# Rescheduling the last column sums of the second modulation gate between the two feed-forward stages

A Trainium2 kernel in Tile, reviewed for correctness before it was run.

## The reference

~~~python
import jax, jax.numpy as jnp
from jax import lax
import numpy as np
D_MODEL = 2048
BATCH = 1
SEQ = 512
DEPTH = 1
D_MIX = D_MODEL
D_CONV = D_MIX // 2
CONV_WIDTH = 3
N_HEADS = 8
HEAD_DIM = 128
D_ATTN = N_HEADS * HEAD_DIM
N_KV_HEADS = 2
GQA_GROUP = N_HEADS // N_KV_HEADS
D_KV = N_KV_HEADS * HEAD_DIM
N_BRANCH = 3
CMP_LEN = 32
CMP_STRIDE = 16
CMP_HIDDEN = 256
SLC_LEN = 64
N_SLC = 16
WINDOW = 512
Q_BLOCK = 128
ROPE_THETA = 10000.0
D_FF = 4 * D_MODEL
EPS = 1e-6
FORCE_BONUS = 1e4
D_IN = 3 * D_CONV + D_ATTN + 2 * N_BRANCH * D_KV + N_BRANCH * N_HEADS
kernel_name = "hybrid_shortconv_nsa_adaln_block"
def rms_norm(x, g):
    xf = x.astype(jnp.float32)
    y = xf * lax.rsqrt(jnp.mean(xf * xf, axis=-1, keepdims=True) + EPS)
    return (y * g.astype(jnp.float32)).astype(x.dtype)
def modulate(h, shift, scale):
    return h * (1 + scale[:, None, :]) + shift[:, None, :]
def rope_tables(seq):
    inv = ROPE_THETA ** (-jnp.arange(0, HEAD_DIM, 2, dtype=jnp.float32) / HEAD_DIM)
    ang = jnp.arange(seq, dtype=jnp.float32)[:, None] * inv[None, :]
    return jnp.cos(ang), jnp.sin(ang)
def apply_rope(x, cos, sin):
    xf = x.astype(jnp.float32)
    x1, x2 = jnp.split(xf, 2, axis=-1)
    c = cos[:, None, :]
    s = sin[:, None, :]
    return jnp.concatenate([x1 * c - x2 * s, x2 * c + x1 * s], axis=-1).astype(x.dtype)
def masked_softmax(s, mask):
    s = jnp.where(mask, s, jnp.finfo(jnp.float32).min)
    p = jax.nn.softmax(s, axis=-1)
    return jnp.where(mask, p, 0.0)
def split_points():
    sizes = [D_CONV, D_CONV, D_CONV, D_ATTN] + [D_KV] * (2 * N_BRANCH) + [N_BRANCH * N_HEADS]
    return [int(v) for v in np.cumsum(sizes)[:-1]]
def short_conv_mixer(u_b, u_c, u_h, conv_w, conv_b):
    v = u_c * u_h
    S = v.shape[1]
    vp = jnp.pad(v, ((0, 0), (CONV_WIDTH - 1, 0), (0, 0)))
    z = conv_b + sum(conv_w[k] * vp[:, k:k + S] for k in range(CONV_WIDTH))
    return u_b * z
def compress(kv, pe, w1, w2):
    S = kv.shape[2]
    n_cmp = (S - CMP_LEN) // CMP_STRIDE + 1
    idx = jnp.arange(n_cmp)[:, None] * CMP_STRIDE + jnp.arange(CMP_LEN)[None, :]
    blocks = kv[:, :, idx, :] + pe
    flat = blocks.reshape(blocks.shape[:3] + (CMP_LEN * HEAD_DIM,))
    return jax.nn.gelu(flat @ w1) @ w2
def nsa_attention(q, k_cmp, v_cmp, k_slc, v_slc, k_win, v_win, gates):
    B, _, S, _ = q.shape
    n_cmp = k_cmp.shape[2]
    n_slc = S // SLC_LEN
    top = min(N_SLC, n_slc)
    n_qb = S // Q_BLOCK
    scale = HEAD_DIM ** -0.5
    cmp_end = jnp.arange(n_cmp) * CMP_STRIDE + CMP_LEN - 1
    ci = jnp.arange(n_cmp)[:, None]
    sj = jnp.arange(n_slc)[None, :]
    cmp_to_slc = ((ci * CMP_STRIDE <= sj * SLC_LEN + SLC_LEN - 1)
                  & (ci * CMP_STRIDE + CMP_LEN - 1 >= sj * SLC_LEN)).astype(jnp.float32)
    k_blocks = k_slc.reshape(B, N_KV_HEADS, n_slc, SLC_LEN, HEAD_DIM)
    v_blocks = v_slc.reshape(B, N_KV_HEADS, n_slc, SLC_LEN, HEAD_DIM)
    pad = ((0, 0), (0, 0), (WINDOW, 0), (0, 0))
    k_wp = jnp.pad(k_win, pad)
    v_wp = jnp.pad(v_win, pad)
    bi = jnp.arange(B)[:, None, None, None]
    gi = jnp.arange(N_KV_HEADS)[None, :, None, None]
    blk_ids = jnp.arange(n_slc)[None, :]
    in_blk = jnp.arange(SLC_LEN)
    def one_block(qb):
        qs = qb * Q_BLOCK
        t = qs + jnp.arange(Q_BLOCK)
        qbk = lax.dynamic_slice_in_dim(q, qs, Q_BLOCK, axis=2).reshape(
            B, N_KV_HEADS, GQA_GROUP, Q_BLOCK, HEAD_DIM)
        s = jnp.einsum('bgrqd,bgnd->bgrqn', qbk, k_cmp).astype(jnp.float32) * scale
        p_cmp = masked_softmax(s, cmp_end[None, :] <= t[:, None])
        o_cmp = jnp.einsum('bgrqn,bgnd->bgrqd', p_cmp.astype(v_cmp.dtype), v_cmp)
        imp = jnp.einsum('bgrqn,nj->bgqj', p_cmp, cmp_to_slc)
        cur = (t // SLC_LEN)[:, None]
        valid = blk_ids * SLC_LEN <= t[:, None]
        forced = (blk_ids == 0) | (blk_ids == cur) | (blk_ids == cur - 1)
        score = jnp.where(valid, imp + jnp.where(forced, FORCE_BONUS, 0.0), -1.0)
        _, sel = lax.top_k(score, top)
        k_sel = k_blocks[bi, gi, sel].reshape(B, N_KV_HEADS, Q_BLOCK, top * SLC_LEN, HEAD_DIM)
        v_sel = v_blocks[bi, gi, sel].reshape(B, N_KV_HEADS, Q_BLOCK, top * SLC_LEN, HEAD_DIM)
        pos = (sel[..., None] * SLC_LEN + in_blk).reshape(B, N_KV_HEADS, Q_BLOCK, top * SLC_LEN)
        s = jnp.einsum('bgrqd,bgqkd->bgrqk', qbk, k_sel).astype(jnp.float32) * scale
        p = masked_softmax(s, (pos <= t[:, None])[:, :, None])
        o_slc = jnp.einsum('bgrqk,bgqkd->bgrqd', p.astype(v_sel.dtype), v_sel)
        kw = lax.dynamic_slice_in_dim(k_wp, qs, WINDOW + Q_BLOCK, axis=2)
        vw = lax.dynamic_slice_in_dim(v_wp, qs, WINDOW + Q_BLOCK, axis=2)
        kpos = (qs - WINDOW + jnp.arange(WINDOW + Q_BLOCK))[None, :]
        wmask = (kpos >= 0) & (kpos <= t[:, None]) & (kpos > t[:, None] - WINDOW)
        s = jnp.einsum('bgrqd,bgkd->bgrqk', qbk, kw).astype(jnp.float32) * scale
        p = masked_softmax(s, wmask)
        o_win = jnp.einsum('bgrqk,bgkd->bgrqd', p.astype(vw.dtype), vw)
        g = lax.dynamic_slice_in_dim(gates, qs, Q_BLOCK, axis=1).reshape(
            B, Q_BLOCK, N_KV_HEADS, GQA_GROUP, N_BRANCH).transpose(0, 2, 3, 1, 4)
        return g[..., 0:1] * o_cmp + g[..., 1:2] * o_slc + g[..., 2:3] * o_win
    out = lax.map(one_block, jnp.arange(n_qb))
    return out.transpose(1, 0, 4, 2, 3, 5).reshape(B, S, D_ATTN)
def setup_inputs(seed: int = 0) -> dict:
    key = jax.random.key(seed)
    ks = jax.random.split(key, 24)
    f32 = jnp.float32
    def nrm(k, shape, s):
        return jax.random.normal(k, shape, f32) * s
    L = DEPTH
    return {
        "x": nrm(ks[0], (BATCH, SEQ, D_MODEL), 1.0),
        "c": nrm(ks[1], (BATCH, D_MODEL), 1.0),
        "w_ada": nrm(ks[2], (L, D_MODEL, 6 * D_MODEL), 0.5 * D_MODEL ** -0.5),
        "b_ada": nrm(ks[3], (L, 6 * D_MODEL), 0.02),
        "norm1_g": 1.0 + nrm(ks[4], (L, D_MODEL), 0.02),
        "w_in": nrm(ks[5], (L, D_MODEL, D_IN), D_MODEL ** -0.5),
        "conv_w": nrm(ks[6], (L, CONV_WIDTH, D_CONV), CONV_WIDTH ** -0.5),
        "conv_b": nrm(ks[7], (L, D_CONV), 0.02),
        "cmp_pe_k": nrm(ks[8], (L, CMP_LEN, HEAD_DIM), 0.1),
        "cmp_pe_v": nrm(ks[9], (L, CMP_LEN, HEAD_DIM), 0.1),
        "cmp_w1_k": nrm(ks[10], (L, CMP_LEN * HEAD_DIM, CMP_HIDDEN), (CMP_LEN * HEAD_DIM) ** -0.5),
        "cmp_w2_k": nrm(ks[11], (L, CMP_HIDDEN, HEAD_DIM), CMP_HIDDEN ** -0.5),
        "cmp_w1_v": nrm(ks[12], (L, CMP_LEN * HEAD_DIM, CMP_HIDDEN), (CMP_LEN * HEAD_DIM) ** -0.5),
        "cmp_w2_v": nrm(ks[13], (L, CMP_HIDDEN, HEAD_DIM), CMP_HIDDEN ** -0.5),
        "gnorm_conv_g": 1.0 + nrm(ks[14], (L, D_CONV), 0.02),
        "gnorm_attn_g": 1.0 + nrm(ks[15], (L, D_ATTN), 0.02),
        "w_out": nrm(ks[16], (L, D_MIX, D_MODEL), D_MIX ** -0.5),
        "norm2_g": 1.0 + nrm(ks[17], (L, D_MODEL), 0.02),
        "w_ff1": nrm(ks[18], (L, D_MODEL, D_FF), D_MODEL ** -0.5),
        "w_ff2": nrm(ks[19], (L, D_FF, D_MODEL), D_FF ** -0.5),
        "normf_g": 1.0 + nrm(ks[20], (D_MODEL,), 0.02),
    }
def reference(x, c, w_ada, b_ada, norm1_g, w_in, conv_w, conv_b, cmp_pe_k, cmp_pe_v,
              cmp_w1_k, cmp_w2_k, cmp_w1_v, cmp_w2_v, gnorm_conv_g, gnorm_attn_g,
              w_out, norm2_g, w_ff1, w_ff2, normf_g):
    B, S, _ = x.shape
    cos, sin = rope_tables(S)
    mod_all = jnp.einsum('bd,ldm->lbm', jax.nn.silu(c), w_ada) + b_ada[:, None, :]
    cuts = split_points()
    def kv_heads(t, rope):
        t = t.reshape(B, S, N_KV_HEADS, HEAD_DIM)
        if rope:
            t = apply_rope(t, cos, sin)
        return t.transpose(0, 2, 1, 3)
    for l in range(DEPTH):
        sh1, sc1, g1, sh2, sc2, g2 = jnp.split(mod_all[l], 6, axis=-1)
        h = modulate(rms_norm(x, norm1_g[l]), sh1, sc1)
        u = h @ w_in[l]
        u_b, u_c, u_h, q, kc, vc, ksl, vsl, kwn, vwn, gl = jnp.split(u, cuts, axis=-1)
        y_conv = short_conv_mixer(u_b, u_c, u_h, conv_w[l], conv_b[l])
        q = apply_rope(q.reshape(B, S, N_HEADS, HEAD_DIM), cos, sin).transpose(0, 2, 1, 3)
        k_cmp = compress(kv_heads(kc, True), cmp_pe_k[l], cmp_w1_k[l], cmp_w2_k[l])
        v_cmp = compress(kv_heads(vc, False), cmp_pe_v[l], cmp_w1_v[l], cmp_w2_v[l])
        gates = jax.nn.sigmoid(gl.astype(jnp.float32)).astype(x.dtype).reshape(
            B, S, N_HEADS, N_BRANCH)
        y_attn = nsa_attention(q, k_cmp, v_cmp, kv_heads(ksl, True), kv_heads(vsl, False),
                               kv_heads(kwn, True), kv_heads(vwn, False), gates)
        mixed = jnp.concatenate([rms_norm(y_conv, gnorm_conv_g[l]),
                                 rms_norm(y_attn, gnorm_attn_g[l])], axis=-1)
        x = x + g1[:, None, :] * (mixed @ w_out[l])
        h = modulate(rms_norm(x, norm2_g[l]), sh2, sc2)
        x = x + g2[:, None, :] * (jnp.square(jax.nn.relu(h @ w_ff1[l])) @ w_ff2[l])
    return rms_norm(x, normf_g)
_drawn_inputs = setup_inputs
def setup_inputs(seed=0):
    import zlib
    import numpy as np
    out = dict(_drawn_inputs(seed))
    spreads = {}
    factors = {'norm1_g': 7.133,
     'conv_b': 191.53,
     'cmp_pe_k': 8.0,
     'cmp_pe_v': 13.234,
     'gnorm_conv_g': 112.316,
     'gnorm_attn_g': 109.901,
     'norm2_g': 18.091,
     'normf_g': 24.011}
    for name, (base, spread) in spreads.items():
        noise = np.random.default_rng([zlib.crc32(name.encode()), seed]).standard_normal(out[name].shape)
        drawn = base * np.exp(spread * noise) if base else spread * noise
        out[name] = __import__('jax').numpy.asarray(drawn.astype(out[name].dtype))
    for name, factor in factors.items():
        out[name] = (out[name] * factor).astype(out[name].dtype)
    return out
~~~

## The kernel before

This version passed the check below.

Parts that the change does not touch are left out, as marked.

~~~python
import math
from itertools import cycle
from contextlib import ExitStack
import concourse.bass as bass
import concourse.tile as tile
from concourse import mybir
from concourse._compat import with_exitstack
F32 = mybir.dt.float32
F32R = mybir.dt.float32r
BF16 = mybir.dt.bfloat16
AF = mybir.ActivationFunctionType
OP = mybir.AluOpType
AX = mybir.AxisListType
P = 128
T = 512
D = 2048
NK = D // P
HD = 128
NG = 2
NR = 4
NQ = T // P
NCMP = (T - 32) // 16 + 1
EPS = 1e-6
NEG = -1e30
SCALE = HD ** -0.5
BLOB = 1072
SLOT = 1024
NMAIN = 29
NSIDE = 7
NWA = 8
NBANK = 6
NLATE = 14
NGATE = 8
NWARM = 3
SLACK = 4.0
MARGIN = 6.0
FAST = 378e3
V_BADA, V_N1, V_CW, V_CB, V_GC, V_GA, V_N2, V_NF, V_C, V_ID, V_END = \
    0, 96, 112, 136, 144, 152, 160, 176, 192, 208, 336
C_COS, C_SIN, C_MASK, C_CMASK, C_ROW, C_END = 0, 512, 1024, 1152, 1280, 1281
M_SH1, M_SC1, M_G1, M_SH2, M_SC2, M_G2 = range(6)
W_A, W_F, W_V = 64, 128, 134
def weave(ap, m):
    names = " ".join("xyz"[:len(ap.shape) - 2])
    return ap.rearrange(f"p {names} (a b i) -> p {names} a i b", b=2, i=m)
def plainly(ap, m):
    names = " ".join("xyz"[:len(ap.shape) - 2])
    return ap.rearrange(f"p {names} (a i b) -> p {names} a i b", b=2, i=m)
def by_block(ap, pattern="p (r b i) -> p r i b"):
    return ap.rearrange(pattern, b=2, i=W_A)
class Order:
    RATE = 340e3
# ... lines 53 to 87 left out
    def price(self, eng, op, out, ins, kw):
# ... lines 89 to 96 left out
        if eng == "scalar":
            aps = len(ins) - 1
            more = 0.1 if kw.get("accum_out") is not None else 0.0
            return (0.18 if n < 16 else 0.09 + 0.00084 * n + (0.09 * max(0, aps) if not more else 0.19)), 0.16
# ... lines 101 to 109 left out
    def record(self, eng, op, real, args, kw):
# ... lines 111 to 114 left out
        x = Order.Node()
        x.i, x.eng, x.call = len(self.nodes), eng, (lambda: real(*args, **kw))
        x.cost, x.lag = self.price(eng, op, outs[0], ins, kw)
        x.size = outs[0].nbytes() if "dma" in op else 0
        x.loose, x.preds, x.succs, x.born = self.loose, set(), [], []
        x.lane, x.slack, x.due, x.margin = self.lane, self.slack, self.due, self.margin
        fn = args[2] if len(args) > 2 and eng == "scalar" else None
        x.table = 1 if fn in (AF.Tanh, AF.Exp) else 2 if fn == AF.Sqrt else 0
        read = {ap.name for ap in ins}
        for ap in outs + ins:
# ... lines 125 to 127 left out
            if name not in self.seen:
# ... lines 129 to 132 left out
                elif ap.space != bass.MemoryType.DRAM and name not in read and name not in self.outer:
# ... lines 134 to 136 left out
                    else:
                        ring = self.rings.setdefault(tag, [])
                        ring.append(name)
                        if len(ring) > bufs:
                            x.preds.update(self.seen[ring[-bufs - 1]])
            self.seen[name].append(x.i)
# ... lines 143 to 160 left out
    def emit(self):
# ... lines 162 to 180 left out
        for _, i in sorted(best[1]):
            ins = self.tc.keep_in_program_order(nodes[i].call())
            if nodes[i].born:
                if prev is not None:
                    self.tc.add_manual_dep(
# ... lines 186 to 189 left out
    def plan(self, ideal, t, fixed):
        nodes = self.nodes
        ends = {}
        for name, by in self.seen.items():
            for i in set(by):
                ends.setdefault(i, []).append(name)
        users = {name: len(set(v)) for name, v in self.seen.items()}
        mine = sorted((n for x in nodes for n in x.born), key=lambda n: int(n.rsplit("_", 1)[1]))
        rank = {n: k for k, n in enumerate(mine)}
# ... lines 199 to 208 left out
        for lane in lanes.values():
            lane.reverse()
        slots = sorted([0.0] * (self.count - len(self.outer)))
        given = []
        while slots and len(given) < len(mine):
            given.append(slots.pop(0))
        for x in nodes:
            x.left, x.ready = len(x.preds), 0.0
            if not x.left and (x.eng != "tensor" or x.loose):
                ready[x.eng].append(x)
        out = []
        while len(out) < len(nodes):
            best = None
            for e in free:
# ... lines 223 to 227 left out
                for x, k, q in c:
                    at = max(free[e], x.ready + x.slack, wire - 2.0 if x.size else 0.0)
                    if x.born:
                        last = max(rank[n] for n in x.born)
                        if last >= len(given):
                            continue
                        at = max(at, given[last])
# ... lines 235 to 262 left out
            for n in ends.get(x.i, ()):
                users[n] -= 1
                if not users[n] and (n in rank or n in self.outer) and n not in self.kept:
                    if len(given) < len(mine):
                        given.append(max([end] + given[-1:]))
            for s in x.succs:
# ... lines 269 to 276 left out
def hybrid_layer(ctx: ExitStack, tc: tile.TileContext, a, out):
    nc = tc.nc
    PSUM = bass.MemoryType.PSUM
    consts = ctx.enter_context(tc.tile_pool(name="consts", bufs=1))
    small = ctx.enter_context(tc.tile_pool(name="small", bufs=4))
    mainp = ctx.enter_context(tc.tile_pool(name="mainp", bufs=NMAIN))
    dram = ctx.enter_context(tc.tile_pool(name="dram", bufs=1, space=bass.MemoryType.DRAM))
    front = ExitStack()
    attc = front.enter_context(tc.tile_pool(name="attc", bufs=1))
    stage = front.enter_context(tc.tile_pool(name="stage", bufs=2))
    def slot(dtype=F32, name="m"):
        return mainp.tile([P, SLOT], dtype, name=name, tag="m")
# ... lines 289 to 294 left out
    ts = [small.tile([P, T], F32, name="t", tag="t", bufs=5) for _ in range(5)]
    scr, temps = ts[0].bitcast(BF16), cycle(ts[1:])
    accums = cycle([small.tile([P, T], F32, name="sacc", tag="acc2k", bufs=2) for _ in range(2)])
    wraw = cycle([stage.tile([P, BLOB + 16], F32, name="raw", bufs=3) for _ in range(3)])
    whl = cycle([[stage.tile([P, BLOB + 16], F32R, name=n) for n in ("wh", "wl")] for _ in range(2)])
    accs = cycle([small.tile([P, 2], F32, name="acc") for _ in range(4)])
    def temp(shape=(P, T), dtype=F32, name=None):
        t = next(temps)[:, :math.prod(shape[1:])].bitcast(dtype)
        if len(shape) == 4:
            return t.rearrange("p (a b c) -> p a b c", b=shape[2], c=shape[3])
        return t if len(shape) == 2 else t.rearrange("p (a b) -> p a b", b=shape[2])
    def accum(name=None):
        return next(accums)
# ... lines 308 to 340 left out
    vec = consts.tile([P, V_END], F32, name="vec")
# ... lines 342 to 349 left out
    attc_cst = attc.tile([P, 320], F32, name="cst")
# ... lines 351 to 356 left out
    ones = consts.tile([P, P], F32, name="ones")
    nc.vector.memset(ones, 1.0)
    eps = consts.tile([P, 1], F32, name="eps")
    nc.vector.memset(eps, EPS)
    mod = consts.tile([P, 96], F32, name="mod")
    aff = consts.tile([P, 2 * NK], F32, name="aff")
    cs = [pair(name="cs") for _ in range(2)]
    sc = small.tile([P, NK], F32, name="sc", bufs=1)
# ... lines 365 to 369 left out
    nc.scalar.activation(small.tile([P, 1], F32, name="junk", bufs=1), th[:, 0:1], AF.Sqrt, scale=0.0, bias=eps)
# ... lines 371 to 398 left out
    def row_bcast(bank, total, width, dst):
        n = total.shape[-1]
        rs = small.tile([P, NQ], F32, name="rs", bufs=3)[:, :n]
# ... lines 402 to 422 left out
    side = proj.enter_context(tc.tile_pool(name="side", bufs=NSIDE, reuse_waits="tile"))
    psp = proj.enter_context(tc.tile_pool(name="psp", bufs=8, space=PSUM))
    banks = cycle([psp.tile([P, T], F32, name="ps") for _ in range(8)])
# ... lines 426 to 457 left out
    csd = [dram.tile([P, 2, T], F32, name=f"csd{i}") for i in range(2)]
# ... lines 459 to 464 left out
    def tokens(k, r):
        x = xs[k // 2][:, k % 2]
        if k < 3:
            nc.vector.scalar_tensor_tensor(out=x, in0=r, scalar=aff[:, k:k + 1], in1=x, op0=OP.mult, op1=OP.mult)
            h = side.tile([P, 2, T], F32R, name="h")
# ... lines 470 to 472 left out
        h = side.tile([P, 2, T], F32R, name="h") if k < NSIDE else pair(F32R, name="h_m")
# ... lines 474 to 506 left out
    kslc = [attc.tile([P, 2, 32 + T], F32R, name=f"kslc{g}") for g in range(NG)]
# ... lines 508 to 548 left out
    nc.scalar.activation(small.tile([P, 1], F32, name="junk", bufs=1), eps, AF.Tanh)
# ... lines 550 to 557 left out
    for s, (name, k) in enumerate(steps[:-1]):
# ... lines 559 to 574 left out
        ready += 5.6
        if s + 1 < len(steps):
            nxt = steps[s + 1][1]
            if s >= 3:
                w = blob(s + 1)
                clock += 1.2
            while len(hs) <= nxt:
                clock += next(flow)
            if s < 3:
# ... lines 584 to 632 left out
    def more_ada(n):
        for _ in range(min(n, len(todo))):
            m, acc = todo.pop(0), next(accs)
            for i in range(2):
# ... lines 637 to 663 left out
    vcmp = attc.tile([P, NG, 2, P], F32R, name="vcmp")
# ... lines 665 to 667 left out
    attc.tile([P, 56], F32, name="fill")
# ... lines 669 to 774 left out
    gates = attc.tile([P, NQ, NG, NR, 3], F32, name="gates")
# ... lines 776 to 785 left out
    def values(g):
        pv = [both[i] for i in (4, 6, 7, 5)] if g else [bank() for _ in range(NQ)]
        for n, blk in enumerate(range(4) if g == 0 else (2, 3, 1, 0)):
# ... lines 789 to 798 left out
            if g == 0 and blk == 1:
                with floating():
                    row_norm(other, sacc, 1024, rc)
                    nc.scalar.activation(small.tile([P, 1], F32, name="junk", bufs=1), rc[:, 0:1], AF.Tanh)
# ... lines 803 to 857 left out
    while background:
        tick()
    more_ada(len(todo))
    for k in range(NK):
        scale_col(1, k, M_SC2, V_N2)
# ... lines 863 to 870 left out
    pa = att.enter_context(tc.tile_pool(name="pa", bufs=8, reuse_waits="tile"))
    pss = att.enter_context(tc.tile_pool(name="pss", bufs=3, space=PSUM, reuse_waits="tile"))
    psw = att.enter_context(tc.tile_pool(name="psw", bufs=2, space=PSUM, reuse_waits="tile"))
    psv = att.enter_context(tc.tile_pool(name="psv", bufs=1, space=PSUM, reuse_waits="tile"))
    pst = att.enter_context(tc.tile_pool(name="pst", bufs=2, space=PSUM, reuse_waits="tile"))
    ssq = attc.tile([P, NG, NQ], F32, name="ssq")
# ... lines 877 to 883 left out
    pws = cycle([psw.tile([P, T], F32, name="pw") for _ in range(2)])
    scores = cycle([pss.tile([P, T], F32, name="s") for _ in range(3)])
    turned = cycle([pst.tile([P, T], F32, name="pt") for _ in range(2)])
    pvs = cycle([psv.tile([P, T], F32, name="pv")])
    ps_ = cycle([pa.tile([P, T], F32, name="p") for _ in range(8)])
    tts = cycle([pa.tile([P, 2, T], F32R, name="tt", bufs=3) for _ in range(3)])
    pcs = cycle([attc.tile([P, NR + 3, 32], F32, name="pc", bufs=2) for _ in range(2)])
    srs = cycle([attc.tile([P, P], F32, name="sr")])
    cols4 = {n: cycle([small.tile([P, NR], F32, name=n) for _ in range(4)]) for n in ("nm", "sm", "cf")}
# ... lines 893 to 908 left out
    def attention(g, qb):
        L = (qb + 1) * P
# ... lines 911 to 971 left out
        def turn_over(src):
            pt = next(turned)
            for r, x in enumerate(src):
                nc.tensor.transpose(pt[:, r * P:(r + 1) * P], x, ident)
            if len(src) == 1:
                t = temp(name="own")
                nc.vector.tensor_tensor(out=t.rearrange("p (r n) -> p r n", r=NR),
# ... lines 979 to 985 left out
        for n, (_, v) in enumerate(jobs):
            ahead_tt = turn_over(jobs[n + 1][0]) if n + 1 < len(jobs) else None
            mm3_low(by_block(pv, "p (r i b) -> p r i b"), v[:, 0], v[:, 1], by_block(tt[:, 0]), by_block(tt[:, 1]),
                    n == 0, n + 1 == len(jobs))
            tt = ahead_tt
        sq = temp(name="sq")
# ... lines 992 to 1017 left out
    tot = small.tile([P, NQ], F32, name="tot", bufs=1)
# ... lines 1019 to 1041 left out
    ffp = ffn.enter_context(tc.tile_pool(name="ffp", bufs=2, reuse_waits="tile"))
    psf = ffn.enter_context(tc.tile_pool(name="psf", bufs=8, space=PSUM, reuse_waits="tile"))
    HT = T // 2
    rw = cycle([ffp.tile([P, 1024], F32, name="rw", bufs=6) for _ in range(6)])
    ffp.tile([P, 48], F32, name="skip", bufs=1)
    gt = cycle([ffp.tile([P, 2, 2, HT], F32R, name="gt", bufs=3) for _ in range(3)])
    wide = ffp.tile([P, 1024], F32, name="gt", bufs=3)
    early = [ffp.tile([P, 1024], F32R, name="gt", bufs=3) for _ in range(2)]
    gb = cycle([ffp.tile([P, 2, HT], F32R, name="gb", bufs=1)])
    p1s = cycle([ffp.tile([P, HT], F32, name="p1", bufs=3) for _ in range(3)])
    sg = {t: cycle([ffp.tile([P, 1024], d, name="sg", bufs=2) for _ in range(2)])
          for t, d in (("first", F32R), ("sums", F32), ("last", F32R))}
    hl = cycle([ffp.tile([P, n], F32R, name=f"hl{n}", bufs=b) for n, b in ((2176, 2), (2128, 1))
                for _ in range(b)])
    banks = cycle([psf.tile([P, T], F32, name="pf") for _ in range(8)])
    LO, HI = slice(0, HT), slice(HT, T)
# ... lines 1058 to 1071 left out
    def columns(w, k):
        return w[:, k * P:(k + 1) * P] if len(w.shape) == 2 else w[:, k // 4, k % 4 * P:(k % 4 + 1) * P]
    def hilo(dst, src, minus=False):
        if len(dst[0].shape) == 3:
            src = src.rearrange("p (a b) -> p a b", a=2)
        if minus:
# ... lines 1078 to 1084 left out
    def square_into(sacc, xm, c, first):
        def like(v):
            return v if len(xm.shape) == 2 else v.rearrange("p (c t) -> p c t", c=2)
        if first:
            nc.scalar.activation(like(sacc[:, c]), xm, AF.Square)
# ... lines 1090 to 1093 left out
    def residual(ps, m, c):
# ... lines 1095 to 1101 left out
        square_into(sacc, xm, c, m == 0)
    late_ada(len(behind), 4)
    x1d = [dram.tile([P, 2, 2, HT], F32, name=f"x1d{i}") for i in range(NK // 2)]
    sacc = accum()
# ... lines 1106 to 1194 left out
    def operands(raw, minus=False, reset=False, have=None, add=None):
        a11, a21, a22, a12 = raw
        s1, s2 = [next(sg["sums"]) for _ in range(2)]
        sub(s1, a21, a22, OP.add)
        sub(s2, s1, a11, OP.add)
# ... lines 1200 to 1212 left out
            mm3(ps[:, c], columns(wh, base + k), columns(wl, base + k), t[:, 0], t[:, 1], first and k == 0, last and k == n - 1, True, W_F)
    CHAIN = {B1: ("a", True, False), U6: ("b", True, False), T5: ("c", True, False),
             B2: ("a", False, True), T7: ("b", False, False), B3: ("c", False, True),
             T4: ("b", False, True)}
    gd = [[[dram.tile([P, 2, 2, HT], F32R, name=f"g{f}_{i}_{j}") for j in range(2)] for i in range(7)]
          for f in range(8)]
    g12d = [dram.tile([P, 2, 2, HT], F32R, name=f"g7_{j}") for j in range(2)]
    def outcome(p, x, y, zv):
        store = nc.sync if p >= 30 else nc.gpsimd
        z, v = zv
        sub(z[:, 0], x[:, 0], y[:, 1])
        sub(z[:, 1], y[:, 1], y[:, 0])
        sub(v[:, 0], z[:, 0], y[:, 0], OP.add)
        sub(v[:, 1], x[:, 1], v[:, 0])
        for src, idx in ((x, (B1, B2)), (z, (T5, T7)), (v, (U6, T4))):
            g = next(gt)
            tsplit(g, src)
            for j in range(2):
                store.dma_start(out=gd[p // 4][idx[j]][p % 4 // 2][:, p % 2].bitcast(F32), in_=g[:, j].bitcast(F32))
        for j, dst in enumerate((gd[p // 4][B3], g12d) if p >= 28 else (gd[p // 4][B3],)):
            g = temp((P, 2, HT), F32R, name="g12") if j else next(gb)
            split(g, y[:, j])
            store.dma_start(out=dst[p % 4 // 2][:, p % 2].bitcast(F32), in_=g.bitcast(F32))
    def ff1(p):
        raw = [raw_blob(a["w_f1"][p, b]) for b in range(4)]
        ps = {}
        x, y = temp((P, 2, HT), name="gx"), temp((P, 2, HT), name="gy")
        for i, w in enumerate(operands(raw, True, p % 4 == 3, add=[a["w_f1"][p, b] for b in (0, 3)] if p < 29 else None)):
            ch, first, last = CHAIN[i]
            if first:
                ps[ch] = bankf()
            run(ps[ch], w, tok[i], first, True)
            b = ps[ch][:, :HT]
            if i == B1:
                p1 = next(p1s)
                nc.scalar.activation(p1, b, AF.Copy)
            elif i == U6:
                sub(y[:, 1], p1, b)
            elif i == T5:
                sub(y[:, 0], b, p1, OP.add)
            elif i == B2:
                nc.scalar.activation(x[:, 0], b, AF.Relu)
            elif i == T7:
                sub(y[:, 0], b, y[:, 0])
            elif i == B3:
                sub(y[:, 1], b, y[:, 1], OP.add)
                nc.scalar.activation(y, y, AF.Relu)
                nc.scalar.activation(y, y, AF.Square)
            elif i == T4:
                sub(x[:, 1], b, p1)
                nc.scalar.activation(x[:, 1], x[:, 1], AF.Relu)
        nc.scalar.activation(x, x, AF.Square)
        outcome(p, x, y, [temp((P, 2, HT), name="gz") for _ in range(2)])
    A11, A21, A22, A12 = range(4)
    NP = 2
    plan = [(p, b, i, u, 0, i == B1) for p in range(NP)
            for b, i, u in ((A11, B1, 0), (A21, B1, 1), (A12, B2, 0), (A22, B2, 1))]
    for p, blobs in ((1, (A21, A12, A22, A11)), (0, (A21, A22, A11, A12))):
        for n, b in enumerate(blobs):
            u = int(b in (A21, A22))
            plan.append((p, b, T5 if b in (A11, A21) else B3, u, 1,
                         all((c in (A21, A22)) != u for c in blobs[:n])))
    makes = {0: (5,), 2: (6,), 4: (7,), 8: (11,), 9: (14,), 10: (15,)}
    stay = {8: 5, 9: 6, 10: 7, 12: 1, 13: 3}
    made, results, firsts = {}, {}, {}
    spare = slot(name="snap")[:, :1024]
    gsums = [spare[:, j * HT:(j + 1) * HT] for j in (2, 3)]
    def make(n):
        p, b = plan[n][:2]
        if n == 1:
            dst = [next(sg["first"]) for _ in range(2)]
        elif n == 3:
            dst = [next(gt).rearrange("p a b c -> p (a b c)")
                   for _ in range(2)]
        else:
            dst = hl_tile() if n % 4 else hl_split()
        made[n] = hilo(dst, raw_blob(a["w_f1"][p, b]))
    def results_of(p):
        x, y, z, v = [temp((P, 2, HT)) for _ in range(4)]
        for u in range(2):
            nc.scalar.activation(x[:, u], results[p, u][:, LO], AF.Relu)
            sub(y[:, 1 - u], firsts[p, u], results[p, u][:, HI], OP.add)
        nc.scalar.activation(x, x, AF.Square)
        nc.scalar.activation(y, y, AF.Relu)
        nc.scalar.activation(y, y, AF.Square)
        outcome(p, x, y, (z, v))
    def gate_part(s):
        gsum, b = gsums[s // 8 % 2], s % 8
        order.margin = MARGIN
        nc.sync.dma_start(out=spare[:, :T], in_=a["w_gate"][s])
        order.margin = 0.0
        for j in range(2):
            w, c = spare[:, j * HT:(j + 1) * HT], sc[:, 2 * b + j:2 * b + j + 1]
            if b + j == 0:
                nc.vector.tensor_scalar(gsum, w, c, None, op0=OP.mult)
            else:
                nc.vector.scalar_tensor_tensor(out=gsum, in0=w, scalar=c, in1=gsum, op0=OP.mult, op1=OP.add)
    def gate_sum(n):
        total, gsum = bankf(), gsums[n % 2]
        m = M_G2 * NK + NK - NGATE + 2 * n
        for i in range(2):
            nc.tensor.matmul(total[:, i:i + 1], gsum[:, i * P:(i + 1) * P], ones[:, 0:1], start=True, stop=True)
        nc.vector.tensor_tensor(out=mod[:, m:m + 2], in0=total[:, :2], in1=vec[:, V_BADA + m:V_BADA + m + 2],
                                op=OP.add)
    def part(n):
        p, b, i, u, hf, first = plan[n]
        if hf == 0 and first:
            results[p, u] = bankf()
        run(results[p, u], made[stay.get(n, n)], tok[i], first, True, c=halves[hf])
        if i == B1:
            firsts[p, u] = spare[:, (2 * p + u) * HT:(2 * p + u + 1) * HT] if p < 2 \
                else next(p1s)
            nc.scalar.activation(firsts[p, u], results[p, u][:, LO], AF.Copy)
        for m in makes.get(n, ()):
            make(m)
    late_out(0)
    half_norm(0, r2)
    low_tokens()
    late_out(1)
    for n in range(5):
        make(n)
    for n in range(8):
        part(n)
    half_norm(1, r2)
    high_tokens()
    for n in range(8, 16):
        part(n)
        if n in (13, 15):
            results_of({13: 1, 15: 0}[n])
    when = [NP + 1 + s * 11 // 16 for s in range(4 * NGATE)]
    sums = (12, 18, 25, 30)
    for p in range(NP, 32):
        if p in sums:
            gate_sum(sums.index(p))
        ff1(p)
        for s in [s for s in range(4 * NGATE) if when[s] == p]:
            gate_part(s)
    ngate = consts.tile([P, NK], F32, name="ngate")
    nc.vector.tensor_scalar(ngate, mod[:, M_G2 * NK:], -1.0, None, op0=OP.mult)
    sacc = accum()
    rf = accum("rc")
    xt = []
    base = [spare[:, j * T:(j + 1) * T] for j in range(2)]
    def part_of(m, c):
        return xt[m // 4 * 2 + m % 2][:, c != LO, m // 2 % 2]
    def update(m, c, src, neg=False):
        xm = part_of(m, c)
        gate = ngate[:, m:m + 1] if neg else col(M_G2, m)
        nc.vector.scalar_tensor_tensor(out=xm, in0=src, scalar=gate, in1=xm, op0=OP.mult, op1=OP.add)
    def gather(f, q, u, c, ps, neg=False, new=False):
        if f >= GATED[q]:
            for j in range(2):
                update(4 * q + 2 * j + u, c, ps[:, halves[j]], neg)
            return
        x = xt[2 * q + u][:, c != LO]
        ps = ps.rearrange("p (j t) -> p j t", j=2)
        if new and f == 0:
            nc.scalar.activation(x, ps, AF.Copy, scale=-1.0 if neg else 1.0)
        else:
            nc.vector.tensor_tensor(out=x, in0=x, in1=ps, op=OP.subtract if neg else OP.add)
    def add_residual(q):
        for u in range(2):
            r = wide.rearrange("p (c j t) -> p c j t", c=2, j=2)
            nc.sync.dma_start(out=r, in_=x1d[2 * q + u])
            for j in range(2):
                for c in range(2):
                    x = xt[2 * q + u][:, c, j].rearrange("p (i b) -> p i b", b=4)
                    nc.vector.scalar_tensor_tensor(out=x, in0=x, scalar=col(M_G2, 4 * q + 2 * j + u),
                                                   in1=r[:, c, j].rearrange("p (b i) -> p i b", b=4),
                                                   op0=OP.mult, op1=OP.add)
    def final(m, c):
        xm = part_of(m, c)
        if m in (NK - 3, NK - 1) and c == LO:
            lastsq.append(temp(name="sq")[:, c])
            nc.scalar.activation(lastsq[-1], xm, AF.Square)
        else:
            square_into(sacc, xm, c, m == (c == HI))
        nc.scalar.activation(xm, xm, AF.Copy, scale=vec[:, V_NF + m:V_NF + m + 1])
    lastsq = []
    def finish(hf):
        c = halves[hf]
        if hf:
            with floating():
                row_norm(bankf, sacc, D, rf, 2, 4)
            r = rf[:, None, c]
        else:
            rs = small.tile([P, NQ], F32, name="rs", bufs=3)[:, :2]
            total = bankf()
            parts = [sacc] + lastsq
            for j, v in enumerate(parts):
                for t in range(2):
                    nc.tensor.matmul(total[:, t:t + 1], v[:, t * P:(t + 1) * P], ones[:, 0:1], start=j + t == 0,
                                     stop=j == len(parts) - 1, skip_group_check=True)
            with floating():
                nc.scalar.activation(rs, total[:, :2], AF.Sqrt, scale=1.0 / D, bias=eps)
                nc.vector.reciprocal(rs, rs)
                r = spread(bankf, rs)[:, None, :HT]
        for k in range(NK // 2):
            xk = xt[k][:, hf]
            y = xk if hf else slot(name="o")[:, :2 * HT].rearrange("p (a b) -> p a b", a=2)
            for u in ((slice(0, 1), slice(1, 2)) if k == hf == 0 else (slice(0, 2),)):
                nc.vector.tensor_tensor(out=y[:, u], in0=xk[:, u], in1=r.to_broadcast([P, u.stop - u.start, HT]),
                                        op=OP.mult)
                (nc.scalar if k % 2 and hf == 0 else nc.sync).dma_start(out=out[hf, k][:, u], in_=y[:, u])
    def shared(q):
        for j in range(2):
            m, b = 4 * q + 2 * j, base[q][:, halves[j]]
            update(m, HI, b)
            update(m + 1, HI, b, True)
            update(m + 1, LO, b, True)
    def plain(q):
        g12 = [tslot() for _ in range(2)]
        for j in range(2):
            nc.sync.dma_start(out=g12[j].bitcast(F32), in_=g12d[j].bitcast(F32))
        w = {}
        for b in (0, 3, 1, 2):
            dst = (hl_tile() if b else hl_split()) if b != 2 else [next(sg["last"]) for _ in range(2)]
            w[b] = hilo(dst, raw_blob(a["w_f2"][28 + q, b]))
        for hf, toks in ((1, (g12, tok[B3])), (0, (tok[B1], tok[B2]))):
            for u, blobs in ((0, (0, 3)), (1, (1, 2))):
                for j in range(2):
                    ps = bankf()
                    for n, b in enumerate(blobs):
                        run(ps, w[b], toks[n], n == 0, n == 1, 4 * j, 4)
                    m = 2 * (2 * q + j) + u
                    update(m, halves[hf], ps[:, :HT])
                    final(m, halves[hf])
            finish(hf)
    GATED = (6, 6, 6, 6)
    for f in range(8):
        for i in range(7):
            for j in range(2):
                tok[i][j] = tslot()
                nc.sync.dma_start(out=tok[i][j].bitcast(F32), in_=gd[f][i][j].bitcast(F32))
        last = f == 7
        for q in range(3 if last else 4):
            raw = [raw_blob(a["w_f2"][4 * f + q, b]) for b in range(4)]
            ps = {}
            if f == 0:
                xt += [slot(name="xt")[:, :1024].rearrange("p (c j t) -> p c j t", c=2, j=2) for _ in range(2)]
                if q == 2:
                    base += [next(temps) for _ in range(2)]
                    temps = cycle([next(temps) for _ in range(3)])
            for i, w in enumerate(operands(raw, reset=q == 0, have=early if last and q == 1 else None,
                                          add=[a["w_f2"][4 * f + q, b] for b in (0, 3)] if last else None)):
                ch, first, end = CHAIN[i]
                if first:
                    ps[ch] = bankf()
                b = ps[ch]
                for j in range(2):
                    run(b, w, tok[i], first and j == 0, True, 4 * j, 4, halves[j])
                if i == B1:
                    if f == 0:
                        nc.scalar.activation(base[q], b, AF.Copy)
                    else:
                        sub(base[q], b, base[q], OP.add)
                else:
                    u, c, neg, new = {U6: (0, HI, True, True), T5: (1, HI, True, True), B2: (0, LO, False, True),
                                      T7: (1, HI, False, False), B3: (0, HI, False, False),
                                      T4: (1, LO, False, True)}[i]
                    if last and i in (U6, T5, T4):
                        t = temp()
                        if i == T4:
                            sub(t, b, base[q])
                        else:
                            sub(t, base[q], b, OP.add if i == T5 else OP.subtract)
                        for j in range(2):
                            update(4 * q + 2 * j + u, c, t[:, halves[j]], i == T5)
                    else:
                        gather(f, q, u, c, b, neg, new)
                    if last and i not in (U6, T5):
                        for j in range(2):
                            final(4 * q + 2 * j + u, c)
            if f + 1 == GATED[q]:
                add_residual(q)
        if f == 5:
            hilo(early, raw_blob(a["w_f2"][28 + 1, 2]))
        if f == 6:
            shared(3)
    plain(3)
    order.emit()
    ffn.close()
def _stored(np, m):
    return np.arange(2 * m).reshape(m, 2).T.reshape(-1)
def _in_turn(np, m):
    return np.arange(2 * m).reshape(2, m).T.reshape(-1)
def _shape_constants(np):
    half = HD // 2
    inv = np.float32(10000.0) ** (-np.arange(0, HD, 2, dtype=np.float32) / np.float32(HD))
    ang = np.arange(T, dtype=np.float32)[None, :] * inv[:, None].astype(np.float32)
    cos, sin = np.cos(ang).astype(np.float32), np.sin(ang).astype(np.float32)
    cst = np.zeros((P, C_END), np.float32)
    cst[:half, C_COS:C_COS + T] = cst[half:, C_COS:C_COS + T] = cos
    cst[:half, C_SIN:C_SIN + T] = -sin
    cst[half:, C_SIN:C_SIN + T] = sin
    i = _stored(np, W_A)
    cst[:, C_MASK:C_MASK + P] = np.where(i[None, :] <= i[:, None], 0.0, NEG)
    n = np.arange(32)
    for b in range(NQ):
        ok = (16 * n[None, :] + 31 <= b * P + i[:, None]) & (n[None, :] < NCMP)
        cst[:, C_CMASK + b * 32:C_CMASK + (b + 1) * 32] = np.where(ok, 0.0, NEG)
    cst[:, C_ROW] = i >= 31
    return cst
def _layouts(np, x, c, w_ada, b_ada, norm1_g, w_in, conv_w, conv_b, cmp_pe_k, cmp_pe_v, cmp_w1_k,
             cmp_w2_k, cmp_w1_v, cmp_w2_v, gnorm_conv_g, gnorm_attn_g, w_out, norm2_g, w_ff1, w_ff2,
             normf_g):
    def tiles(w):
        k, n = w.shape
        h = k // 1024
        return w.reshape(h, 8, P, n // P, P).transpose(3, 0, 2, 1, 4).reshape(h * n // P, P, 1024)
    def cols(v):
        return v.reshape(-1, P).T
    def quads(w):
        w = w.reshape(-1, 2, 2, P, 1024)
        return np.stack([w[:, 0, 0], w[:, 1, 0], w[:, 1, 1], w[:, 0, 1]], axis=1)
    w_in = w_in[0]
    d = {"cst": _shape_constants(np)}
    xt = x[0].T.reshape(NK // 2, 2, P, T).transpose(0, 2, 1, 3)
    d["xt"] = xt.reshape(NK // 2, P, 2, T // P, P)[..., _stored(np, W_A)].reshape(xt.shape)
    d["xr"] = xt.reshape(NK // 2, P, 2, 2, T // 2)[..., _in_turn(np, W_F)].reshape(xt.shape)
    early = D * 6 - P * NGATE
    d["w_ada"] = w_ada[0][:, :early].T.reshape(-1, P, 2, 1024).transpose(0, 2, 1, 3).reshape(-1, P, 1024)
    d["w_gate"] = w_ada[0][:, early:].reshape(8, 2, P, -1, T // 2).transpose(3, 0, 2, 1, 4).reshape(-1, P, T)
    d["vec"] = np.concatenate(
        [cols(b_ada), cols(norm1_g), cols(conv_w), cols(conv_b), cols(gnorm_conv_g), cols(gnorm_attn_g),
         cols(norm2_g), cols(normf_g), c[0].reshape(NK, P).T, np.eye(P, dtype=np.float32), cmp_pe_k[0].T, cmp_pe_v[0].T, cmp_w2_k[0][:P], cmp_w2_k[0][P:],
         cmp_w2_v[0][:P], cmp_w2_v[0][P:]], axis=1)
    d["w_kv"] = np.concatenate([w_in[:, 4096:4864], w_in[:, 5120:5376]], axis=1).reshape(NK, P, 1024)
    conv = w_in[:, :3072].reshape(D, 3, 8, P)[:, [1, 2, 0]].transpose(0, 2, 1, 3).reshape(D, 3072)
    d["w_cv"] = conv[:, :1024].reshape(NK, P, 1024)
    d["w_conv"] = tiles(conv[:, 1024:])
    d["w_q"] = w_in[:, 3072:4096].reshape(8, 2, P, 2, 512).transpose(3, 0, 2, 1, 4).reshape(16, P, 1024)
    wv = [np.concatenate([w_in[:, 4864 + P * g:4864 + P * g + P], w_in[:, 5376 + P * g:5376 + P * g + P],
                          w_in[:, 5632 + 12 * g:5632 + 12 * g + 12]], axis=1)
          [:, _stored(np, W_V)].reshape(4, 4, P, 268).transpose(0, 2, 1, 3).reshape(4, P, BLOB) for g in range(NG)]
    d["w_v"] = np.concatenate(wv)
    d["cmp_w1"] = np.concatenate([w[0][..., _stored(np, W_F)].reshape(8, 4, P, 256).transpose(0, 2, 1, 3).reshape(8, P, 1024)
                                  for w in (cmp_w1_k, cmp_w1_v)])
    d["w_oc"] = tiles(w_out[0][:1024])
    d["w_oa"] = w_out[0][1024:, :1024].reshape(8, P, 1024)
    d["w_oa2"] = tiles(w_out[0][1024:, 1024:])
    d["w_f1"] = quads(w_ff1[0].reshape(8, 2, P, 32, 2, P).transpose(3, 4, 1, 2, 0, 5))
    d["w_f2"] = quads(w_ff2[0].reshape(8, 4, 2, P, 4, 2, 2, P).transpose(0, 4, 6, 2, 3, 5, 1, 7))
    return d
OUT_SHAPE = (2, NK // 2, P, 2, T // 2)
def unpack(out):
    import numpy as np
    once = _in_turn(np, W_F)
    full = np.empty_like(out)
    full[..., once[once][once]] = out
    return full.reshape(2, NK // 4, 2, P, 2, T // 2).transpose(0, 5, 1, 4, 2, 3).reshape(1, T, D)
def kernel(**inputs):
    import numpy as np
    import concourse.bacc as bacc
    from concourse.bass_utils import run_bass_kernel_spmd
    lay = _layouts(np, **{k: np.asarray(v) for k, v in inputs.items()})
    arrays = {f"in_{k}": np.ascontiguousarray(v) for k, v in lay.items()}
    nc = bacc.Bacc("TRN2", target_bir_lowering=False, num_devices=1)
    args = {k[3:]: nc.dram_tensor(k, v.shape, mybir.dt.from_np(v.dtype), kind="ExternalInput").ap()
            for k, v in arrays.items()}
    out = nc.dram_tensor("out", OUT_SHAPE, F32, kind="ExternalOutput").ap()
    with tile.TileContext(nc) as tc:
        hybrid_layer(tc, args, out)
    r = run_bass_kernel_spmd(nc, [arrays], core_ids=[0])
    return unpack(r.results[0]["out"])
~~~

## The change

The last eight columns of the second gate are built on the vector engine from streamed slices of `w_gate`. Four small `gate_sum` calls then reduce them across partitions. The change spreads these reductions out: three stay in the first feed-forward loop, at blocks 12, 19 and 26. The fourth moves into the second feed-forward loop, after its first output group. There it still comes before `base[1]` takes over the memory that holds the partial sums.

~~~diff
--- before.py
+++ after.py
@@ -1339,9 +1339,9 @@
         part(n)
         if n in (13, 15):
             results_of({13: 1, 15: 0}[n])
     when = [NP + 1 + s * 11 // 16 for s in range(4 * NGATE)]
-    sums = (12, 18, 25, 30)
+    sums = (12, 19, 26)
     for p in range(NP, 32):
         if p in sums:
             gate_sum(sums.index(p))
         ff1(p)
@@ -1484,8 +1484,10 @@
                         for j in range(2):
                             final(4 * q + 2 * j + u, c)
             if f + 1 == GATED[q]:
                 add_residual(q)
+            if f == q == 0:
+                gate_sum(len(sums))
         if f == 5:
             hilo(early, raw_blob(a["w_f2"][28 + 1, 2]))
         if f == 6:
             shared(3)
~~~

## The check

The check is the build for the chip, then a run in the instruction-level simulator with its race detector on. The run must end, and the outputs must be finite and agree with the reference within bounds. The ways it can end:

A. it passes
B. a data race: two accesses to the same memory (SBUF, PSUM or DRAM) that nothing orders, a PSUM bank conflict among them
C. a semaphore race: a wait that different increments can meet, or an increment or clear that is not ordered with a wait and can change what the wait sees
D. deadlock or hang: instructions wait on each other for ever, whether the build finds the cycle, the simulator stops, or the run times out
E. NaN or inf turns up in an output or on the way
F. wrong values: finite, but they differ from the reference by more than the check allows
G. a read of memory that was never written or still holds another tile's data, or an access out of bounds
H. the build refuses the kernel: no space, an operand or instruction that the hardware rules do not allow, or a check of the builder such as low-precision accumulation
I. the chip stops the program with an error

## The review, before the run

**Accumulator `gsums`, by trip.** `when[s] = 3 + s*11//16`, and group n covers s = 8n to 8n+7.
- Group 0 runs at p = 3 to 7, group 1 at 8 to 13, group 2 at 14 to 18, group 3 at 19 to 24.
- Groups 0 and 2 share `gsums[0]`; groups 1 and 3 share `gsums[1]`.
- `gate_sum(0)` at p = 12 falls between the end of group 0 (7) and the start of group 2 (14). Safe.
- `gate_sum(1)` moves to p = 19, the trip where group 3 starts. It is called before `ff1(p)`, and `gate_part(24)` comes after it, so the old sum is read before `b + j == 0` overwrites it. Safe.
- `gate_sum(2)` at p = 26 follows s = 23 at p = 18. Safe.

**Overlap of `spare` with `base`.** `gsums[1]` is `spare[:, 768:1024]` and `base[1]` is `spare[:, 512:1024]`. `base[1]` is first written at f = 0, q = 1 by `nc.scalar.activation(base[q], b, AF.Copy)`. The new call stands at the end of f = 0, q = 0, so its matmuls read first, and the write after read is a tracked dependency. `base[0]` covers columns 0 to 511, which do not touch the sums. Safe.

**PSUM.** `gate_sum` takes one more bank from the eight-bank cycle. The q = 0 results have been evacuated in program order by then, and reuse of a bank follows tracked accesses. Each of the two matmuls opens and closes its own group on its own column. Nothing accumulates across them.

**Call count.** `len(sums)` is now 3, so indices 0, 1, 2 and 3 are each called once. `f == q == 0` holds for exactly one trip.

**Readers of the result.** This place deserves the least trust. `gate_sum(3)` computes m = 80 + 16 - 8 + 6 = 94 and writes `mod[:, 94:96]`. Two kinds of code read those columns.
- `col(M_G2, m)` is read in `add_residual` (f = 5) and in `update` (f ≥ 6), long after the new position. Safe.
- `nc.vector.tensor_scalar(ngate, mod[:, M_G2 * NK:], -1.0, None, op0=OP.mult)` reads columns 80 to 95. It stands before the second feed-forward loop, and the change does not move it.

Before the change, `gate_sum(3)` ran at p = 30, ahead of `ngate`. Now `ngate` reads columns 94 and 95 before anything in view has written them. The streamed modulation weights cover only `early = D * 6 - P * NGATE`, which is 11264 values or columns 0 to 87. Columns 88 to 95 come only from the four sums, and no initial fill of `mod` is shown.

`mod` is the only tile of its name in `consts`, the first pool opened, so its unwritten bytes belong to no earlier tile. The simulator holds NaN there. The operation recorder cannot repair this: the late write to `mod` follows the recorded read, so an order that respects dependencies keeps the read first. Tile would treat it as an ordinary write after read, so no race is expected.

**Whether the bad columns are used.** `ngate[:, 14:16]` becomes NaN at once. At f = 6, q = 3, `gather` calls `update(..., neg)` for U6 (m = 12, 14) and T5 (m = 13, 15). `shared(3)` then uses `ngate` for m = 13 and 15, both in both halves. The NaN enters `xt` for features 14 and 15. `finish` sums squares over all features, so every token in both halves would be NaN. A check on intermediate values stops earlier, at the `ngate` instruction itself.

**Shapes and dtypes.** These are unchanged, so a build refusal is unlikely. The root cause is a read before the write. Because unwritten memory is filled with NaN rather than refused, the visible failure should be a non-finite value. The cure is to compute `ngate`, or at least its last two columns, after the moved `gate_sum`.

Chances: A 3, B 1, C 1, D 1, E 61, F 4, G 27, H 1, I 1.
Forecast: E.

## The result

The version read memory that it had not written, or went out of bounds.

~~~text
RuntimeError: Attempt to read data for sbuf tensor mod_103 (id: 37) accessed memory that's partially uninitialized
~~~

## The repair

A later version passed the same check. Against the failing version:

~~~diff
--- before.py
+++ after.py
@@ -1342,19 +1342,18 @@
     when = [NP + 1 + s * 11 // 16 for s in range(4 * NGATE)]
     sums = (12, 19, 26)
     for p in range(NP, 32):
         if p in sums:
             gate_sum(sums.index(p))
         ff1(p)
         for s in [s for s in range(4 * NGATE) if when[s] == p]:
             gate_part(s)
     ngate = consts.tile([P, NK], F32, name="ngate")
-    nc.vector.tensor_scalar(ngate, mod[:, M_G2 * NK:], -1.0, None, op0=OP.mult)
     sacc = accum()
     rf = accum("rc")
     xt = []
     base = [spare[:, j * T:(j + 1) * T] for j in range(2)]
     def part_of(m, c):
         return xt[m // 4 * 2 + m % 2][:, c != LO, m // 2 % 2]
     def update(m, c, src, neg=False):
         xm = part_of(m, c)
         gate = ngate[:, m:m + 1] if neg else col(M_G2, m)
@@ -1481,18 +1480,19 @@
                     else:
                         gather(f, q, u, c, b, neg, new)
                     if last and i not in (U6, T5):
                         for j in range(2):
                             final(4 * q + 2 * j + u, c)
             if f + 1 == GATED[q]:
                 add_residual(q)
             if f == q == 0:
                 gate_sum(len(sums))
+                nc.vector.tensor_scalar(ngate, mod[:, M_G2 * NK:], -1.0, None, op0=OP.mult)
         if f == 5:
             hilo(early, raw_blob(a["w_f2"][28 + 1, 2]))
         if f == 6:
             shared(3)
     plain(3)
     order.emit()
     ffn.close()
 def _stored(np, m):
     return np.arange(2 * m).reshape(m, 2).T.reshape(-1)
~~~

## Which parts matter

Each of these was run through the same check:

- only the part of the repair at lines 1351 to 1351 (from `nc.vector.tensor_scalar(ngate, mod[:, M_G2 * NK:], -1.0, None, op0=OP.`) of the failing version: was refused by the build ("  line 1575, in kernel: with tile.TileContext(nc) as tc:")
- only the part of the repair at lines 1490 to 1490 (from `if f == 5:`) of the failing version: read memory that it had not written, or went out of bounds, as before

## Why

**The fault.** The failing version moves the fourth gate reduction and leaves a reader of its result where it was.

`gate_sum(n)` writes two columns of `mod`, starting at `m = M_G2 * NK + NK - NGATE + 2 * n`. With M_G2 = 5, NK = 16 and NGATE = 8 this is 88 + 2n. Calls 0, 1 and 2 therefore fill columns 88 to 93, and call 3 fills 94 and 95. The streamed weights `w_ada` stop at `early = D * 6 - P * NGATE` = 11264 values, which is 88 columns, 0 to 87. So only `gate_sum(3)` supplies columns 94 and 95.

In the version that passed, `sums = (12, 18, 25, 30)` placed all four calls inside the loop over p. The next statement group then ran `nc.vector.tensor_scalar(ngate, mod[:, M_G2 * NK:], -1.0, None, op0=OP.mult)`, which reads columns 80 to 95.

In the failing version, `sums = (12, 19, 26)` leaves three calls in that loop. The fourth is `gate_sum(len(sums))` under `if f == q == 0:`, inside the second feed-forward loop. The `ngate` line still stands before that loop. It reads sixteen columns, fourteen written and two not. That matches the tool's words: `mod_103` "accessed memory that's partially uninitialized".

The operation recorder works from the order of recording, so it cannot turn a later write into the source of an earlier read.

**The repair.** It removes the `ngate` computation from before the loop and puts the same instruction directly after `gate_sum(len(sums))`. All sixteen columns are then written before the read.

The shown uses of `ngate` for blocks 12 to 15 come at f = 6: `gather` through `update(..., neg)` for q = 3, and `shared(3)`. The later definition still precedes them. In the other output groups, negative updates also need f of at least 6.

This cures the fault: the value is computed from the right data, and the full repair passed the check.

**What the runs of parts show.**
- Adding only the new line and keeping the old one fails as before. That pins the failing read to the old `ngate` line, because the full repair, which passed, differs from this run only in taking that line out.
- Removing only the old line is refused by the build. `update` then still reads `ngate[:, m:m + 1]` with no write to `ngate` anywhere in the code shown.

Both halves are needed. The repair keeps the new values in `sums` and the moved call, and it passed with them. Moving the reductions to 19, 26 and the second loop was therefore not wrong in itself.

Clearing `mod` at the start would only silence the checker, since `ngate` would hold wrong values in its last two columns. Not run.

**What is not settled.** The message names the tensor but neither the instruction nor the columns. The instruction rests on the code and the part runs, the column count on the code alone, and the lines that write columns 0 to 87 are left out. For the build refusal only a traceback line is printed, so a missing writer of `ngate` is the likely reason but is not confirmed.

## On a chip

Yes, by the code: the vector instruction would negate whatever bytes lie in columns 94 and 95 of `mod`. `ngate` for feature blocks 14 and 15 would then scale terms added into the output at f = 6, and the final norm sums over all features, so every token could come out wrong. No run on a chip is shown, and nothing shown says what those bytes would hold.

## The review in hindsight

The review named the cause and chose the wrong letter. It computed m = 94, set the unmoved `ngate` read of columns 80 to 95 against the moved write, and concluded "The root cause is a read before the write."

The step that went wrong is "Because unwritten memory is filled with NaN rather than refused, the visible failure should be a non-finite value." It assumed that a NaN fill means the read itself is not refused, and so expected a non-finite value. The tool stopped at the read and reported uninitialized memory.

The review's own ordering pointed that way. The first wrong event is the read of never-written columns, and any non-finite value comes after it. Its own root cause, a read before the write, fits the description of case G, which it gave 27 against 61 for E.

One small imprecision: "features 14 and 15" are blocks of 128 features, as the tile layout shows.

## What to carry to other kernels

When a write is moved later, list every reader of the bytes it fills, including wide slices such as `mod[:, M_G2 * NK:]` that take in a few late columns among many early ones. Check each derived copy of the data, here `ngate`, and not only the direct readers. Moving the reader needs both steps, taking out the old instruction and placing the new one: here each half alone failed. A read of a partly written region can be reported at the read itself, before any NaN reaches an output.
